# A change to a kernel

A Trainium2 kernel in raw Bass. Each change is traced through the code before it is run; then its result is given, and at the end why.

## The inputs

From the reference program:

~~~python
D_MODEL = 1024
BATCH = 1
SEQ = 256
DEPTH = 1
PLE_DIM = 256
HEAD_DIM = 64
FOX_HEADS = 8
RWKV_HEADS = 8
FOX_WIDTH = FOX_HEADS * HEAD_DIM
RWKV_WIDTH = RWKV_HEADS * HEAD_DIM
MIX_WIDTH = FOX_WIDTH + RWKV_WIDTH
Q_BLOCK = 128
DECAY_LORA = 64
ICLR_LORA = 64
GATE_LORA = 128
FOX_IN = 4 * FOX_WIDTH + FOX_HEADS
RWKV_IN = 3 * RWKV_WIDTH + DECAY_LORA + ICLR_LORA + GATE_LORA
IN_WIDTH = FOX_IN + RWKV_IN
FOX_SPLIT_IDX = (FOX_WIDTH, 2 * FOX_WIDTH, 3 * FOX_WIDTH, 4 * FOX_WIDTH)
RWKV_SPLIT_IDX = (RWKV_WIDTH, 2 * RWKV_WIDTH, 3 * RWKV_WIDTH,
                  3 * RWKV_WIDTH + DECAY_LORA, 3 * RWKV_WIDTH + DECAY_LORA + ICLR_LORA)
N_EXPERTS = 32
TOP_K = 4
EXPERT_FF = 1024
SWIGLU_LIMIT = 7.0
SWIGLU_ALPHA = 1.702
MOE_BLOCK = 256
NORM_EPS = 1e-6
GN_EPS = 64e-5
kernel_name = "fox_rwkv7_hybrid_moe_ple_block"
~~~

The reference program's inputs, by name, type and shape:

~~~text
x: float32 [1, 256, 1024]
p: float32 [1, 1, 256, 256]
mix_norm: float32 [1, 1024]
w_in: float32 [1, 1024, 3848]
fox_f_bias: float32 [1, 8]
fox_q_norm: float32 [1, 64]
fox_k_norm: float32 [1, 64]
rwkv_mu: float32 [1, 1792]
rwkv_w0: float32 [1, 512]
rwkv_w2: float32 [1, 64, 512]
rwkv_a0: float32 [1, 512]
rwkv_a2: float32 [1, 64, 512]
rwkv_g2: float32 [1, 128, 512]
rwkv_k_k: float32 [1, 512]
rwkv_k_a: float32 [1, 512]
rwkv_r_k: float32 [1, 8, 64]
rwkv_ln_w: float32 [1, 512]
rwkv_ln_b: float32 [1, 512]
w_out: float32 [1, 1024, 1024]
moe_norm: float32 [1, 1024]
w_router: float32 [1, 1024, 32]
b_router: float32 [1, 32]
w_gu: float32 [1, 32, 1024, 2048]
b_gu: float32 [1, 32, 2048]
w_down: float32 [1, 32, 1024, 1024]
b_down: float32 [1, 32, 1024]
ple_norm: float32 [1, 1024]
w_ple_gate: float32 [1, 1024, 1024]
w_ple_proj: float32 [1, 256, 1024]
final_norm: float32 [1024]
~~~

## The kernel

This version passes the check below. Parts that the changes do not touch are left out, as marked.

~~~python
from contextlib import ExitStack
import concourse.bass as bass
from concourse import mybir
F32 = mybir.dt.float32
F16 = mybir.dt.float16
I32 = mybir.dt.int32
ALU = mybir.AluOpType
ACT = mybir.ActivationFunctionType
AX = mybir.AxisListType
P = 128
D = 1024
SEQ = 256
TB = SEQ // P
KD = D // P
PLE = 256
HD = 64
NHEAD = 8
NJ = NHEAD * HD // P
# ... lines 19 to 29 left out
SLOTS = 64
NCH = SEQ // SLOTS
NITEM = NE + SEQ * TOPK // SLOTS
IW = NITEM + 1
NSLOT = 6
PW = 512
FAR = 1000.0
PLACE = (8, 9, 0, 1, 2, 10, 3, 6, 11, 7, 4, 5, 12, 13, 14)
NEXTRA = 3
NHALF = 7
PAD = -3.0e38
FOXW, RW0 = NHEAD * HD, 4 * NHEAD * HD + NHEAD
ZP = [(RW0 + 3 * FOXW, 256), (RW0 + FOXW, PW), (RW0, PW), (RW0 + 2 * FOXW, PW),
      (0, PW), (FOXW, PW), (3 * FOXW, PW), (2 * FOXW, PW)]
Z_PIECE = [0] * 2 + [1] * 4 + [2] * 4 + [3] * 4 + [4] * 4 + [5] * 4 + [6] * 4
NZ = len(Z_PIECE)
N_SHIFT = 14
Z_DONE = [2, 6, 10, 14, 18, 22, 26, NZ + 3]
def layout(spec):
    at, out = 0, {}
    for name, n in spec:
        out[name] = (at, at + n)
        at += n
    return out, at
CONST, NCONST = layout([("blk", P), ("inclT", CH), ("strictT", CH), ("m0", CH)]
                       + [(f"m{k}T", CH) for k in range(6)]
                       + [("eye", CH), ("causal", P), ("reset", SEQ), ("tri", P), ("ones", SEQ),
                          ("iota_s", 2 * SLOTS), ("delta", NHEAD), ("iota_i", IW), ("thr", 1), ("fold", NE), ("fold8", NHEAD), ("eval", P),
                          ("far", P)])
PARAM, NPARAM = layout([("mix", KD), ("moe", KD), ("ple", KD), ("mu", N_SHIFT), ("w0", NJ), ("a0", NJ), ("k_k", NJ),
                        ("k_a", NJ), ("r_k", NJ), ("ln_w", NJ), ("ln_b", NJ), ("qn", 1), ("kn", 1), ("fb", 1), ("ident", P)])
# ... lines 61 to 68 stand in the diff
MIX_ORDER += [("x", 0), ("sc", 0), ("u", 0), ("sc", 1), ("d", 0), ("zh", 28), ("z", 28), ("y", 0)]
for _c in range(1, NC):
    MIX_ORDER += [("x", _c), ("pt", _c - 1), ("u", _c), ("o", _c - 1)] + [("sc", _c + 1), ("d", _c)] * (_c < NC - 1) + [("y", _c)]
MIX_ORDER += [("pt", NPAIR - 1), ("o", NPAIR - 1)]
PE_STEPS = ([f"hT{k}" for k in range(KD)] + ["z0", "z1"] + [f"z{n}" for n in range(2, 7)] + ["uwua"]
            + [f"z{n}" for n in range(7, 10)] + ["g", "ssk"] + [f"z{n}" for n in range(10, 18)] + ["bn"])
PE_STEPS += [f"{kind}{n}" for kind, n in MIX_ORDER if kind not in ASIDE]
PE_STEPS += ["var", "xo00", "xo01", "T00", "xo10", "T01", "xo11", "T10", "lt0", "T11", "lg0", "lt1", "lg1", "rank", "pp0", "pp2",
             "rrT", "grT", "count", "pos", "ri", "gi", "ei"]
ON_VECTOR = {"ma": ["at"], "aa": ["aa", "mq1", "cen"], "qsq": ["qsq"], "ffa": ["ffabs"], "fc": ["fc"],
             "qn": ["qn", "ksqf"], "kn": ["kn"]}
ON_SCALAR = {"qss": ["qln"], "kss": ["kln"], "qexp": ["qrs"], "kexp": ["krs"],
             "ff": ["ffh"], "ffe": ["ffe", "ffl"], "fg": ["fg"]}
mixv, mixa = [], []
for kind, n in MIX_ORDER:
    mixv += ON_VECTOR.get(kind, [])
    mixa += ON_SCALAR.get(kind, [])
    if kind == "z":
        mixa += [f"z{n}"]
    elif kind == "q":
        mixv += [f"mq{n + 1}"] * (n < 5) + {3: ["mks"], 5: ["mki"]}.get(n, [])
        mixa += [f"q{n}"] + {1: ["kp"], 2: ["vp"], 4: ["bp"]}.get(n, [])
    elif kind in ("t", "tt"):
        mixv += [f"t{n}"] * (kind == "t") + [f"tt{n}"]
    elif kind == "sc":
        mixv += [f"mx{n}"]
        mixa += [f"p{n}"]
    elif kind == "pt":
        mixv += [f"pr{n}"]
        mixa += [f"pt{n}"]
    elif kind == "o":
# ... lines 100 to 104 left out
    elif kind in ("x", "y"):
        mixa += [f"{kind}{n}"]
DVE_STEPS = (["init", "hn0", "hn1"] + [f"hT{k}" for k in range(0, KD, 2)]
# ... lines 108 to 111 left out
ACT_STEPS = (["ssq0", "rstd0", "ssq1", "rstd1"] + [f"hT{k}" for k in range(1, KD, 2)]
# ... lines 113 to 115 left out
def fox_rwkv7_moe_ple(nc, t, out):
    with ExitStack() as ctx:
# ... lines 118 to 121 left out
        PS = ctx.enter_context(nc.psum_tensor("PS", [P, 8, 512], F32))
        PSF = PS[:, :, :].rearrange("p b n -> p (b n)")
        ring = sb("ring", [P, NSLOT, KD * PW])
        con = sb("con", [P, NCONST])
        prm = sb("prm", [P, NPARAM])
        xq = sb("xq", [P, TB * D])
        hT = sb("hT", [P, KD, SEQ])
        B = sb("B", [P, 15, D])
# ... lines 130 to 134 left out
        wff = sb("wff", [P, KD, NHEAD])
        wr = sb("wr", [P, KD, NE])
        brt = sb("brt", [P, NE])
        S = sb("S", [P, 2, NJ * HD])
# ... lines 139 to 163 left out
        def bank(b, w=512):
            return PS[:, b, 0:w]
        def banks16(b):
            return PSF[:, b * 512:b * 512 + 1024].rearrange("p (g c) -> p g c", g=16)
        def two(b):
            return PSF[:, b * 512:b * 512 + 1024]
        xs = xq[:, :].rearrange("p (b d) -> p b d", b=TB)
        QT = xq[:, 0:D].rearrange("p (j t) -> p j t", j=NJ)
        KT = xq[:, D:2 * D].rearrange("p (j t) -> p j t", j=NJ)
        scale_x = [B[:, PLACE[b], 0:P] for b in range(TB)]
        AR = B[:, PLACE[10]:PLACE[10] + 2, :].rearrange("p a n -> p (a n)").rearrange("p (g s c) -> p g s c", g=16, s=2)
        rzf = rz[:, :, :].rearrange("p a b -> p (a b)")[:, 0:1024]
        att = [a[:, 0:768].rearrange("p (h n) -> p h n", h=2) for a in (rzf, lora)]
        attT = flat(1)[:, 0:768]
        mixT = hT
        PP = B[:, 12, :].rearrange("p (b n) -> p b n", b=TB)
        extra = [B[:, 4 * a:4 * a + 4, :].rearrange("p a n -> p (a n)") for a in range(NEXTRA)]
        h2T = B[:, 12:14, :].rearrange("p a n -> p (a n)").rearrange("p (k t) -> p k t", k=KD)
        wgate = ring[:, 3:5, :]
        gfin = ring[:, 5, 0:D]
        gate, junk = ring[:, 0, 0:2 * D], ring[:, 1, :]
        wproj0 = hT[:, :, :].rearrange("p a b -> p (a b)")[:, 0:2 * PW].rearrange("p (k n) -> p k n", k=2)
        wproj1 = B[:, 13, 0:PW], B[:, 13, PW:2 * PW]
        centre = XU[:, 0, 0:CH]
        pTt = XU[:, :, :].rearrange("p a n -> p (a n)").rearrange("p (k t) -> p k t", k=2)
        ht2 = hT[:, :, :].rearrange("p a b -> p (a b)")
        dead = CONST["blk"][0]
        bdn = con[:, dead:dead + PW]
        early = (B[:, 13, 0:PW], B[:, 13, PW:2 * PW], LZ[:, :, :].rearrange("p a b -> p (a b)"),
                 con[:, dead + PW:dead + 2 * PW], FG[:, 2:4, :].rearrange("p a b -> p (a b)"), stash[:, 8 * PW:9 * PW])
        kept = stash[:, 0:8 * PW]
        NEARLY, KEPT_ITEM = len(early), 17
        e_g, e_s, e_l, e_act = (ht2[:, 512 * a:512 * a + 512] for a in range(4))
        fv2 = FV[:, :, :].rearrange("p a b -> p (a b)")
# ... lines 198 to 204 stand in the diff
        GTs = rzf[:, 512:768]
        LT = [rzf[:, 512 + b * P:512 + (b + 1) * P] for b in range(TB)]
        OHB = rzf[:, 768:768 + SLOTS]
        ysb = B[:, 14, 0:512]
        Xg = B[:, 14, 512:1024]
        LG = S[:, 1, 0:72].rearrange("p (b e) -> p b e", b=TB)
        LGR = S[:, 1, 72:144].rearrange("p (b e) -> p b e", b=TB)
        TOP = S[:, 1, 144:160].rearrange("p (b n) -> p b n", b=TB)
        CK = LZ[:, :, :].rearrange("p a b -> p (a b)")[:, 0:3 * P]
        SCORES = (6, 0, 6, 0)
        STATE_X, STATE_U, STATE_D, STATE_Y = (4 * 512 + SEQ * n for n in (0, 1, 0, 2))
        R = S[:, 0, :].rearrange("p (s e) -> p s e", e=NE)
        RR = aT.rearrange("p (s e) -> p s e", e=NE)
        RRT, GRT = lora[:, 0:SEQ], lora[:, SEQ:2 * SEQ]
        SEL4 = lora[:, 2 * SEQ:3 * SEQ].rearrange("p (b n) -> p b n", b=TB)
        OH = lora[:, 768:768 + IW]
        EF = lora[:, 848:848 + IW]
        s_x = [sem(f"x{b}_landed") for b in range(TB)]
        s_prm = sem("parameters_landed")
        s_in = sem("constants_landed")
        s_aux = sem("small_weights_landed")
        s_slot = [sem(f"slot{i}_landed") for i in range(NSLOT)]
        s_bd = sem("b_down_landed")
        s_x2 = sem("x_again_landed")
        s_bt = sem("expert_bias_landed")
        s_we = [sem(f"expert_piece{q}_landed") for q in range(6)]
        s_odd = [sem(f"odd_expert_piece{q}_landed") for q in range(3, 6)]
        s_early = sem("kept_item_first_rows_landed")
        s_kept = sem("kept_item_second_piece_landed")
        s_ple = sem("layer_projection_landed")
# ... lines 235 to 238 left out
        s_dve = sem("vector_steps_done")
        s_act = sem("scalar_steps_done")
# ... lines 241 to 253 left out
        s_glu = sem("glu_clamped")
        s_sig = sem("glu_sigmoid_done")
        s_eact = sem("expert_activation_done")
        s_atp = sem("activation_transposed")
        s_aT = sem("transposed_activation_in_sbuf")
        s_ysb = sem("expert_output_in_sbuf")
        s_scat = sem("expert_output_added")
        s_tpe = sem("tail_tensor_steps_done")
        s_tdve = sem("tail_vector_steps_done")
        s_tact = sem("tail_scalar_steps_done")
        s_out = sem("output_stored")
        def value(names):
            return {n: i + 1 for i, n in enumerate(names)}
        pe_at = value(PE_STEPS)
        dve_at, act_at = value(DVE_STEPS), value(ACT_STEPS)
        TPE_STEPS = ["s0", "s1", "pl1", "t00", "t01", "t10", "gate0", "t11", "gate1", "gate2", "gate3", "gate4"]
        TDVE_STEPS = ["x300", "x301", "hT00", "x310", "x311", "hT10", "half0", "half1",
                      "gp0", "x40", "gp1", "x41", "part0", "out00", "out01", "gp2", "x42", "gp3", "x43", "gain10", "sum1", "part1",
                      "gp4", "x44", "sq4", "out11"]
        TACT_STEPS = ["hT01", "sq00", "sq01", "ln0", "rstd0", "hT11", "sq10", "sq11", "ln1", "rstd1", "gate0", "sq0",
                      "gate1", "sq1", "lnA", "rstdA", "gate2", "sq2", "gate3", "sq3", "gate4", "lnB", "rstdB", "out10"]
        tpe_at, tdve_at, tact_at = value(TPE_STEPS), value(TDVE_STEPS), value(TACT_STEPS)
        tables = {"dve": (DVE_STEPS, s_dve), "act": (ACT_STEPS, s_act), "pe": (PE_STEPS, s_pe),
                  "tdve": (TDVE_STEPS, s_tdve), "tact": (TACT_STEPS, s_tact), "tpe": (TPE_STEPS, s_tpe)}
        done = dict.fromkeys(tables, 0)
        def finish(ins, who, name):
            names, s = tables[who]
            assert names[done[who]] == name, (who, names[done[who]], name)
            done[who] += 1
            ins.then_inc(s, 1)
        block = ctx.enter_context(nc.Block())
# ... lines 285 to 296 stand in the diff
                    sp.dma_start(lora[:, :], t["lora"]).then_inc(s_aux, 16)
                    sp.dma_start(wff[:, :, :], t["wff"].rearrange("p (k n) -> p k n", k=KD)).then_inc(s_aux, 16)
                    sp.dma_start(wr[:, :, :], t["wr"].rearrange("p (k n) -> p k n", k=KD)).then_inc(s_aux, 16)
                    sp.dma_start(brt[:, :], t["brt"]).then_inc(s_aux, 16)
            def first_item(q):
                sp.dma_start(ring[:, q, :], t["we"][0, q]).then_inc(s_we[q], 16)
            def after(n):
                sp.wait_ge(s_pe, pe_at[f"z{n}"])
            after(1)
            piece(6, t["wz6"], PW)
            after(5)
            piece(7, t["wz7"], PW)
            after(9)
            first_item(2)
            after(13)
            first_item(3)
            sp.dma_start(kept, t["we"][KEPT_ITEM, 1]).then_inc(s_kept, 16)
            after(17)
            sp.dma_start(ring[:, 4, :], t["wo"][0]).then_inc(s_slot[4], 16)
            after(21)
            sp.dma_start(ring[:, 5, :], t["wo"][1]).then_inc(s_slot[5], 16)
            after(23)
            first_item(0)
            after(NZ + 2)
            first_item(1)
            sp.wait_ge(s_pe, pe_at[f"sc{NPAIR - 1}"])
            sp.dma_start(xq[:, :], t["x"]).then_inc(s_x2, 16)
            sp.wait_ge(s_pe, pe_at[f"y{NC - 1}"])
            for a in range(2):
                sp.dma_start(extra[a], t["we"][1, 3 + a]).then_inc(s_odd[a], 16)
            sp.wait_ge(s_dve, dve_at[f"o{NPAIR - 1}"])
# ... lines 328 to 339 left out
            sp.dma_start(extra[2], t["we"][1, 5]).then_inc(s_odd[2], 16)
# ... lines 341 to 346 left out
            def place(q, odd):
                return extra[q - 3] if odd and q >= 3 else ring[:, q, :]
            def landed(q, odd):
                return s_odd[q - 3] if odd and q >= 3 else s_we[q]
            half = KD * PW // 2
# ... lines 352 to 393 left out
            in_turn(2 * EARLY + 2, False, range(3))
            in_turn(2 * EARLY + 3, True)
            with sp.Fori(EARLY, KEPT_ITEM // 2 - 2) as p:
                in_turn(2 * p + 4, False)
                in_turn(2 * p + 5, True)
            in_turn(KEPT_ITEM - 1, False)
            in_turn(KEPT_ITEM, True, kept_item=True)
            sp.wait_ge(s_used, 6 * KEPT_ITEM + 1)
            for k in range(2):
                sp.dma_start(wproj1[k], t["wproj"][1, :, k * PW:(k + 1) * PW]).then_inc(s_ple1, 16)
            with sp.Fori(KEPT_ITEM // 2 - 1, pairs) as p:
                in_turn(2 * p + 4, False)
                in_turn(2 * p + 5, True)
            for q in range(2):
                sp.wait_ge(s_used, 12 * last_pair + (q + 4))
                sp.dma_start(wgate[:, q, :], t["wgate"][q]).then_inc(s_gate[q], 16)
            sp.wait_ge(s_used, 12 * last_pair + 6)
            sp.dma_start(gfin, t["gfin"]).then_inc(s_gf, 16)
            def store(b, q):
                sp.dma_start(out[:, b, q * PW:(q + 1) * PW], xs[:, b, q * PW:(q + 1) * PW]).then_inc(s_out, 16)
            sp.wait_ge(s_tdve, tdve_at["out00"])
            store(0, 0)
            sp.wait_ge(s_tdve, tdve_at["out01"])
            store(0, 1)
            sp.wait_ge(s_tact, tact_at["out10"])
            store(1, 0)
            sp.wait_ge(s_tdve, tdve_at["out11"])
            store(1, 1)
            sp.wait_ge(s_out, 16 * 4)
        @block.tensor
        def _(pe):
# ... lines 425 to 430 stand in the diff
                pe.wait_ge(s_dve, dve_at[f"hn{b}"])
                for k in range(KD):
# ... lines 433 to 443 stand in the diff
                        pe.wait_ge(s_act, act_at["kln"])
                    elif n > NZ:
                        pe.wait_ge(s_act, act_at["kln"])
                        pe.wait_ge(s_act, act_at[f"z{NZ - 3}"])
                piece = Z_PIECE[n] if n < NZ else 7
                first = n >= NZ or n == 0 or Z_PIECE[n - 1] != piece
                if first and n != NZ:
                    pe.wait_ge(s_slot[piece % NSLOT], 16 * (piece // NSLOT + 1))
                if n == NZ:
                    pe.wait_ge(s_aux, 64)
                width = ZP[piece][1]
                w = ring[:, piece % NSLOT, 0:KD * width].rearrange("p (k c) -> p k c", k=KD)
# ... lines 456 to 461 stand in the diff
                        rows = slice(NE * (k % 4), NE * (k % 4) + NE)
                        four = wff[:, k // 4 * 4:k // 4 * 4 + 4, :].rearrange("p k n -> p (k n)")
                        mm = pe.matmul(PS[rows, z_bank(n), 0:SEQ], four, hT[:, k, :], start=(k < 4), stop=(k >= 4))
                    else:
                        b = n - NZ - 1
                        mm = pe.matmul(bank(z_bank(n)), hT[:, k, b * P:(b + 1) * P], w[:, k, :], **flags)
                if 1 in halves:
                    fin(mm, f"z{n}")
            def sums(b0, src, name):
                for j in range(NJ):
                    mm = pe.matmul(PS[:, b0 + j // 2, (j % 2) * SEQ:(j % 2 + 1) * SEQ], blk, src[:, j, :],
                                   start=True, stop=True)
                fin(mm, name)
            for n in range(7):
                z(n)
            pe.wait_ge(s_act, act_at["lz"])
            pe.wait_ge(s_aux, 64)
            for j in range(NJ):
                cols = slice((j % 2) * SEQ, (j % 2 + 1) * SEQ)
                pe.matmul(PS[:, 4 + j // 2, cols], lora[0:64, j * P:(j + 1) * P], LZ[0:64, 0, :], start=True, stop=True)
                mm = pe.matmul(PS[:, 6 + j // 2, cols], lora[64:P, j * P:(j + 1) * P], LZ[64:P, 0, :],
                               start=True, stop=True)
            fin(mm, "uwua")
            for n in range(7, 10):
                z(n)
            pe.wait_ge(s_act, act_at["swaa"])
            for j in range(NJ):
                mm = pe.matmul(PS[:, 4 + j // 2, (j % 2) * SEQ:(j % 2 + 1) * SEQ],
                               lora[:, FOXW + j * P:FOXW + (j + 1) * P], LZ[:, 1, :], start=True, stop=True)
            fin(mm, "g")
# ... lines 492 to 512 left out
            pe.wait_ge(s_act, act_at["nk"])
            sums(6, b4(7), "bn")
            def columns(i, k, bit):
                return lambda rows, g: level_half(i, k, bit)[rows, g]
            def ar(s):
                return lambda rows, g: AR[rows, g, s, :]
            def masked(rows, g):
                return lora[rows, g * CH:(g + 1) * CH]
            def matrices(kind):
                if kind == "ma":
                    pe.wait_ge(s_act, act_at["g"])
                    pe.wait_ge(s_dve, dve_at["tildes"])
                    fin(per_head((4, blocks(4), ar(0), 1), (6, blocks(4), ar(1), 0)), "ma0")
                elif kind == "aa":
                    pe.wait_ge(s_dve, dve_at["at"])
                    fin(per_head((4, ar(0), blocks(4), 1), (6, blocks(4), ar(0), 0)), "aa0")
                elif kind == "ff":
                    pe.wait_ge(s_act, act_at[f"z{NZ}"])
                    fin(pe.matmul(PS[0:NHEAD, z_bank(NZ), SEQ:2 * SEQ], c_("fold8"), ff4, start=True, stop=True), "ff0")
                elif kind == "qss":
                    pe.wait_ge(s_dve, dve_at["qsq"])
                    pe.wait_ge(s_act, act_at["z21"])
                    sums(0, rzf.rearrange("p (j t) -> p j t", j=NJ), "qss0")
                elif kind == "kss":
                    pe.wait_ge(s_dve, dve_at["ksqf"])
                    pe.wait_ge(s_dve, dve_at["mks"])
                    sums(2, rzf.rearrange("p (j t) -> p j t", j=NJ), "kss0")
            def level(kind, k):
                if kind == "q":
                    pe.wait_ge(s_dve, dve_at[f"mq{k}"])
                    if k > 1:
                        pe.wait_ge(s_dve, dve_at[f"tt{k - 1}"])
                    beside = ()
                    if k == 1:
                        beside = ((4, blocks(1), eye, 0),)
                    elif k == 2:
                        pe.wait_ge(s_act, act_at["ffh"])
                        pe.wait_ge(s_dve, dve_at["cen"])
                        beside = ((2, blocks(2), centred, 0),)
                    elif k == 3:
                        pe.wait_ge(s_act, act_at["vp"])
                        beside = ((2, blocks(1), ar(0), 0),)
                    elif k == 4:
                        pe.wait_ge(s_act, act_at["kp"])
                        pe.wait_ge(s_dve, dve_at["tt3"])
                        beside = ((4, blocks(4), eye, 0),)
                    elif k == 5:
                        pe.wait_ge(s_act, act_at[f"z{NZ - 1}"])
                        beside = ((0, blocks(1), ar(1), 0),)
                    fin(per_head((6, masked, blocks(8), 1), *beside), f"q{k}")
                elif kind == "t":
                    pe.wait_ge(s_act, act_at[f"q{k}"])
                    fin(per_head((6, blocks(14), columns(q_at(k), k, 0), 1), (7, blocks(q_at(k)), columns(14, k, 1), 0), n=CH // 2), f"t{k}")
                else:
                    pe.wait_ge(s_act, act_at[f"q{k}"])
                    fin(per_head((7, blocks(q_at(k)), columns(14, k, 1), 0), n=CH // 2), f"tt{k}")
            def heads(kind, j):
                both = [(2 * j + h2, slice(64 * h2, 64 * h2 + 64)) for h2 in range(2)]
                if kind == "sc":
                    b0 = SCORES[j]
                    if j == 0:
                        pe.wait_ge(s_dve, dve_at["fc"])
                        pe.wait_ge(s_dve, dve_at["kn"])
                        pe.wait_ge(s_act, act_at["q5"])
                    elif j == 1:
                        pe.wait_ge(s_dve, dve_at["mki"])
                    for h2, (h, rows) in enumerate(both):
                        r = slice(rows.start, rows.start + 8)
                        a = CONST["delta"][0] + h
                        pe.matmul(PS[:, b0 + h2, 0:3 * P], con[r, a:a + 1].to_broadcast([8, P]), CK[r, :],
                                  start=True, stop=False, skip_group_check=True)
# ... lines 584 to 588 left out
                elif kind == "pt":
                    pe.wait_ge(s_dve, dve_at[f"pr{j}"])
                    if j == 0:
                        pe.wait_ge(s_act, act_at[f"z{NZ + 1}"])
                        pe.wait_ge(s_act, act_at[f"z{NZ + 2}"])
# ... lines 594 to 599 left out
                else:
                    pe.wait_ge(s_act, act_at[f"pt{j}"])
# ... lines 602 to 607 left out
            def state(kind, c):
# ... lines 609 to 623 left out
                if kind == "x":
                    if c == 0:
                        pe.wait_ge(s_dve, dve_at[f"tt{max(LEVELS)}"])
                        pe.wait_ge(s_act, act_at["bp"])
                    else:
                        pe.wait_ge(s_dve, dve_at[f"s{c - 1}"])
                    mm = both(STATE_X, [(ar_(0), of(S, c % 2)), (blk_(2), blk_(3))])
                elif kind == "u":
                    pe.wait_ge(s_act, act_at[f"x{c}"])
# ... lines 633 to 636 left out
                else:
                    pe.wait_ge(s_dve, dve_at[f"u{c}"])
                    if c:
                        pe.wait_ge(s_act, act_at[f"y{c - 1}"])
                    mm = both(STATE_Y, [(of(S, c % 2), ar_(1)), (of(XU, 1), blk_(12)), (blk_(3), blk_(13))])
                fin(mm, f"{kind}{c}")
            for kind, n in MIX_ORDER:
                if kind == "zh":
                    z(n, halves=(0,))
                elif kind == "z":
                    z(n, halves=(1,) if ("zh", n) in MIX_ORDER else (0, 1))
# ... lines 648 to 655 left out
            def w_out(b, q, ks):
                w = ring[:, 4 + q, :].rearrange("p (k c) -> p k c", k=KD)
                for k in ks:
                    mm = pe.matmul(bank(2 * q + b), mixT[:, k, b * P:(b + 1) * P], w[:, k, :],
                                   start=(k == 0), stop=(k == KD - 1))
                return mm
            fox, rwkv = range(NJ), range(NJ, KD)
            pe.wait_ge(s_dve, dve_at[f"o{NPAIR - 1}"])
            pe.wait_ge(s_slot[4], 32)
            w_out(0, 0, fox)
            pe.wait_ge(s_dve, dve_at["vsq"])
            sums(6, b4(1), "var")
            pe.wait_ge(s_slot[5], 32)
            w_out(0, 1, fox)
            w_out(1, 0, fox)
            w_out(1, 1, fox)
            def x_transposes(b, q):
                pe.wait_ge(s_dve, dve_at[f"xo{b}{q}"])
                for k in range(4):
                    a = (4 * q + k) * P
                    mm = pe.transpose(PS[:, 4 + 2 * b + q, k * P:(k + 1) * P], xs[:, b, a:a + P], ident)
                fin(mm, f"T{b}{q}")
            def logits(b, ks):
                for k in ks:
                    rows = slice(NE * (k % 4), NE * (k % 4) + NE)
                    mm = pe.matmul(PS[rows, b, 0:P], wr[:, k, :], h2T[:, k, b * P:(b + 1) * P], start=(k < 4), stop=(k >= 4))
                return mm
            def folded(b):
                pe.wait_ge(s_dve, dve_at[f"lt{b}"])
                fin(pe.matmul(PS[:, b, P:P + NE], LT[b], c_("fold"), start=True, stop=True), f"lg{b}")
            pe.wait_ge(s_dve, dve_at["mix"])
            fin(w_out(0, 0, rwkv), "xo00")
            fin(w_out(0, 1, rwkv), "xo01")
            x_transposes(0, 0)
            fin(w_out(1, 0, rwkv), "xo10")
            x_transposes(0, 1)
            fin(w_out(1, 1, rwkv), "xo11")
# ... lines 693 to 705 stand in the diff
                if k == 1:
                    fin(mm, f"pp{2 * b}")
            def project_late(b, k):
                mm = pe.matmul(bank(6 + b), pTt[:, k, b * P:(b + 1) * P], wproj1[k], start=(k == 0), stop=(k == 1))
                if b == 1 and k == 1:
                    finish(mm, "tpe", "pl1")
            pe.wait_ge(s_dve, dve_at["sel0"])
            pe.matmul(PS[:, 4, 0:NE], c_("tri"), R[:, 2, :], start=True, stop=True)
            pe.matmul(PS[:, 4, NE:2 * NE], c_("ones")[:, 0:P], R[:, 2, :], start=True, stop=False)
            pe.wait_ge(s_ple, 32)
            project(0, 0)
            pe.wait_ge(s_dve, dve_at["sel1"])
            fin(pe.matmul(PS[:, 4, NE:2 * NE], c_("tri"), R[:, 3, :], start=False, stop=True), "rank")
            project(0, 1)
            def rows4(i):
                return RR[:, i:i + 4, :].rearrange("p a b -> p (a b)")
            def overflow_rows():
                pe.wait_ge(s_act, act_at["pp2"])
                pe.wait_ge(s_dve, dve_at["rr"])
                for b in range(TB):
                    mm = pe.transpose(PS[:, 2, b * P:(b + 1) * P], rows4(4 * b), ident)
                fin(mm, "rrT")
                for b in range(TB):
                    mm = pe.transpose(PS[:, 3, b * P:(b + 1) * P], rows4(8 + 4 * b), ident)
                fin(mm, "grT")
                for b in range(TB):
                    mm = pe.matmul(PS[:, 5, 0:1], SEL4[:, b, :], c_("ones")[:, 0:1], start=(b == 0), stop=(b == 1))
                fin(mm, "count")
            def overflow_places():
                pe.wait_ge(s_dve, dve_at["valid"])
                fin(pe.matmul(PS[:, 0, 0:1], c_("tri"), col[:, 20:21], start=True, stop=True), "pos")
            def overflow_tables():
                pe.wait_ge(s_dve, dve_at["oh"])
                pe.wait_ge(s_act, act_at["grT"])
# ... lines 740 to 754 left out
            def gather(n):
                pe.wait_ge(s_sel, n)
                for b in range(TB):
                    for h in range(2):
                        mm = pe.matmul(PS[64 * h:64 * h + 64, 6, :], PM[:, b, :], xs[:, b, 512 * h:512 * h + 512],
# ... lines 760 to 780 left out
            def product(i, odd, q, bank_, lhs, first, kept_item=False, behind=False, halved=False, front=None):
                weights = extra[q - 3] if odd and q >= 3 else ring[:, q, :]
# ... lines 783 to 794 left out
                elif odd:
                    pe.wait_ge(s_odd[q - 3], 8 * i + 8)
# ... lines 797 to 889 left out
            def last_transposes(b, q):
                pe.wait_ge(s_tdve, tdve_at[f"x3{b}{q}"])
                for k in range(4):
                    a = (4 * q + k) * P
                    mm = pe.transpose(PS[:, 4 + q, k * P:(k + 1) * P], xs[:, b, a:a + P], ident)
                finish(mm, "tpe", f"t{b}{q}")
            def gates(b, q, ks, c0=0, c1=PW):
                w = wgate[:, q, :].rearrange("p (k c) -> p k c", k=KD)
                for k in ks:
                    mm = pe.matmul(PS[:, 2 * q + b if c0 == 0 else 4, 0:c1 - c0], hT[:, k, b * P:(b + 1) * P], w[:, k, c0:c1],
                                   start=(k == 0), stop=(k == KD - 1))
# ... lines 901 to 911 left out
            finish(gates(0, 1, range(KD)), "tpe", "gate1")
            pe.wait_ge(s_tdve, tdve_at["hT10"])
            pe.wait_ge(s_tact, tact_at["hT11"])
            finish(gates(1, 0, range(KD)), "tpe", "gate2")
            finish(gates(1, 1, range(KD), 0, 256), "tpe", "gate3")
            finish(gates(1, 1, range(KD), 256, 512), "tpe", "gate4")
        @block.scalar
        def _(act):
# ... lines 920 to 929 left out
            act.wait_ge(s_dve, dve_at["init"])
            def inverse_root(dst, ss, bias):
                link(act.activation(dst, ss, ACT.Ln, bias=bias, scale=1.0 / D))
                return act.activation(dst, dst, ACT.Exp, scale=-0.5)
            act.preload_act_table_set("natural_log_exp_and_others")
            for b in range(TB):
                act.wait_ge(s_x[b], 16)
                fin(act.activation(hT[:, 4 * b:4 * b + 4, :].rearrange("p a b -> p (a b)"), xs[:, b, :], ACT.Square,
                                   accum_out=col[:, b:b + 1]), f"ssq{b}")
                act.wait_ge(s_act, act_at[f"ssq{b}"])
                fin(inverse_root(col[:, 4 + b:5 + b], col[:, b:b + 1], eps), f"rstd{b}")
            act.preload_act_table_set("sigmoid_and_others")
            act.wait_ge(s_prm, 16)
            for k in range(1, KD, 2):
                pe_done(f"hT{k}")
                fin(act.activation(hT[:, k, :], bank(k, SEQ), ACT.Copy, scale=p_("mix", k)), f"hT{k}")
            def z(n):
# ... lines 947 to 955 left out
                elif n < NZ:
                    fin(act.activation(FG[:, n - 22, :], bank(n % 4, SEQ), ACT.Copy), f"z{n}")
                elif n == NZ:
                    fin(act.activation(ff4, bank(z_bank(n), SEQ), ACT.Copy), f"z{n}")
                else:
                    act.wait_ge(s_dve, dve_at["fc"])
                    fin(act.activation(FV[:, n - NZ - 1, :], bank(z_bank(n)), ACT.Copy, scale=0.5), f"z{n}")
# ... lines 963 to 966 left out
            fin(act.activation(LZ[:, 1, :], LZ[:, 1, :], ACT.Sigmoid), "lz")
            z(6)
            pe_done("uwua")
            for j in range(NJ):
                cols = slice((j % 2) * SEQ, (j % 2 + 1) * SEQ)
                act.activation(b4(3)[:, j, :], PS[:, 4 + j // 2, cols], ACT.Sigmoid, bias=p_("w0", j))
                ins = act.activation(b4(4)[:, j, :], PS[:, 6 + j // 2, cols], ACT.Sigmoid, bias=p_("a0", j))
            fin(ins, "swaa")
            for n in range(7, 10):
                z(n)
            act.wait_ge(s_dve, dve_at["kmax"])
            link(act.activation(flat(7), flat(7), ACT.Ln, scale=2.0 ** 30))
            fin(act.activation(flat(7), flat(7), ACT.Exp, scale=-0.5, bias=epsc[:, 2:3]), "nk")
            act.wait_ge(s_dve, dve_at["scan"])
            act.activation(flat(3), flat(3), ACT.Exp, scale=-DECAY)
            act.activation(flat(9), flat(8), ACT.Exp, scale=-DECAY)
            fin(act.activation(flat(8), flat(8), ACT.Exp, scale=DECAY), "exps")
            pe_done("g")
            fin(act.activation(flat(5), two(4), ACT.Copy), "g")
            for n in range(10, 18):
                z(n)
            def rsqrt(dst, src, eps_col):
                link(act.activation(dst, src, ACT.Ln, bias=eps_col, scale=1.0 / HD))
                return act.activation(dst, dst, ACT.Exp, scale=-0.5)
            for kind, n in MIX_ORDER:
                if kind == "z":
                    z(n)
                elif kind == "ff":
                    pe_done("ff0")
                    fin(act.activation(tmp8[:, 0, :], PS[0:NHEAD, z_bank(NZ), SEQ:2 * SEQ], ACT.Identity,
# ... lines 997 to 1014 stand in the diff
                    pe_done(f"q{n}")
                    fin(act.activation(flat(q_at(n)), two(6), ACT.Copy), f"q{n}")
                    if n == 1:
                        fin(act.activation(flat(7), two(4), ACT.Copy), "kp")
                    elif n == 2:
                        fin(act.activation(flat(3), two(2), ACT.Copy), "vp")
                    elif n == 4:
                        fin(act.activation(flat(6), two(4), ACT.Copy), "bp")
                elif kind == "sc":
                    act.wait_ge(s_dve, dve_at[f"mx{n}"])
                    b0, m = SCORES[n], 16 * (n % 2)
                    for h2 in range(2):
                        act.activation(att[n % 2][:, h2, 0:P], PS[:, b0 + h2, 0:P], ACT.Exp,
                                       bias=col[:, m + h2:m + h2 + 1], accum_out=col[:, m + 4 + h2:m + 5 + h2])
                        ins = act.activation(att[n % 2][:, h2, P:3 * P], PS[:, b0 + h2, P:3 * P], ACT.Exp,
                                             bias=col[:, m + 2 + h2:m + 3 + h2], accum_out=col[:, m + 6 + h2:m + 7 + h2])
                    fin(ins, f"p{n}")
                elif kind == "pt":
                    pe_done(f"pt{n}")
                    if n:
                        pe_done(f"o{n - 1}")
                    fin(act.activation(attT, PSF[:, 1024:1024 + 6 * P], ACT.Copy), f"pt{n}")
                elif kind == "x":
                    pe_done(f"x{n}")
                    fin(act.activation(XU[:, 0, :], PSF[:, STATE_X:STATE_X + SEQ], ACT.Copy), f"x{n}")
                elif kind == "y":
                    pe_done(f"y{n}")
                    fin(act.activation(b4(8)[:, :, n * CH:(n + 1) * CH],
                                       PSF[:, STATE_Y:STATE_Y + SEQ].rearrange("p (j t) -> p j t", j=NJ), ACT.Copy), f"y{n}")
            act.preload_act_table_set("natural_log_exp_and_others")
            pe_done("var")
            fin(rsqrt(flat(1), two(6), epsc[:, 1:2]), "gsd")
            def squares_x(b, q):
                act.wait_ge(s_dve, dve_at[f"xo{b}{q}"])
                spare = (ysb, Xg, xT, rzf[:, 0:512])[2 * b + q]
                fin(act.activation(spare, xs[:, b, 512 * q:512 * q + 512],
# ... lines 1051 to 1055 left out
            def rms(b):
                act.wait_ge(s_dve, dve_at[f"half{b}"])
                act.wait_ge(s_act, act_at[f"sq{b}1"])
# ... lines 1059 to 1078 left out
            act.wait_ge(s_act, act_at["pp0"])
# ... lines 1080 to 1103 left out
            def transposed(b):
                act.wait_ge(s_tpe, tpe_at[f"t{b}1"])
                for k in range(4, KD):
                    ins = act.activation(hT[:, k, b * P:(b + 1) * P], PS[:, 5, (k - 4) * P:(k - 3) * P], ACT.Copy,
                                         scale=p_("ple", k))
                fin_t(ins, f"hT{b}1")
                for q in range(2):
                    act.wait_ge(s_tdve, tdve_at[f"x3{b}{q}"])
                    square(f"sq{b}{q}", 2 * b + q, xs[:, b, q * PW:(q + 1) * PW], PW * (2 * b + q))
            def root(name, dst, ss, bias):
                fin_t(act.activation(dst, ss, ACT.Ln, bias=bias, scale=1.0 / D), f"ln{name}")
                act.wait_ge(s_tact, tact_at[f"ln{name}"])
                fin_t(act.activation(dst, dst, ACT.Exp, scale=-0.5), f"rstd{name}")
            def gated(g, b, c0, c1, bank_, at):
                act.wait_ge(s_tpe, tpe_at[f"gate{g}"])
                fin_t(act.activation(gate[:, b * D + c0:b * D + c1], PS[:, bank_, at:at + c1 - c0],
                                     ACT.Sigmoid, scale=col[:, 4 + b:5 + b]), f"gate{g}")
            def squared(g, b, c0, c1):
                act.wait_ge(s_tdve, tdve_at[f"x4{g}"])
                square(f"sq{g}", 20 + g, xs[:, b, c0:c1], 4 * PW + (PW * g if g < 3 else 3 * PW))
            transposed(0)
            act.preload_act_table_set("natural_log_exp_and_others")
# ... lines 1126 to 1132 left out
            act.preload_act_table_set("sigmoid_and_others")
# ... lines 1134 to 1138 left out
            act.preload_act_table_set("natural_log_exp_and_others")
# ... lines 1140 to 1142 left out
            act.preload_act_table_set("sigmoid_and_others")
# ... lines 1144 to 1148 left out
            act.preload_act_table_set("natural_log_exp_and_others")
# ... lines 1150 to 1153 left out
            fin_t(act.activation(xs[:, 1, 0:PW], xs[:, 1, 0:PW], ACT.Copy, scale=col[:, 15:16]), "out10")
        @block.vector
        def _(v):
# ... lines 1157 to 1166 left out
            def act_done(name):
                v.wait_ge(s_act, act_at[name])
# ... lines 1169 to 1176 left out
            fin(v.memset(S[:, :, :], 0.0), "init")
# ... lines 1178 to 1181 left out
            for k in range(0, KD, 2):
                pe_done(f"hT{k}")
                fin(v.tensor_scalar(hT[:, k, :], bank(k, SEQ), p_("mix", k), None, ALU.mult), f"hT{k}")
# ... lines 1185 to 1231 left out
            def normalise(off, name, scale, step):
                link(tt(xq[:, off:off + D], xq[:, off:off + D], rzf, ALU.mult))
                fin(v.tensor_scalar(xq[:, off:off + D], xq[:, off:off + D], p_(name), scale, ALU.mult, ALU.mult), step)
# ... lines 1235 to 1241 left out
            for kind, n in MIX_ORDER:
                if kind == "ffa":
# ... lines 1244 to 1247 left out
                elif kind == "qsq":
                    act_done("z17")
                    fin(tt(rzf, xq[:, 0:D], xq[:, 0:D], ALU.mult), "qsq")
                elif kind == "fc":
# ... lines 1252 to 1255 left out
                    fin(v.tensor_copy(CK[64:72, :], CK[0:8, :]), "fc")
                elif kind == "qn":
                    act_done("qrs")
                    normalise(0, "qn", HD ** -0.5, "qn")
                    fin(tt(rzf, xq[:, D:2 * D], xq[:, D:2 * D], ALU.mult), "ksqf")
                elif kind == "kn":
                    act_done("krs")
                    normalise(D, "kn", 1.0, "kn")
                elif kind == "ma":
# ... lines 1265 to 1267 left out
                elif kind == "aa":
# ... lines 1269 to 1272 left out
                    fin(tt(b16(14), b16(14), bc("eye"), ALU.add), "aa")
# ... lines 1274 to 1311 left out
                elif kind == "d":
# ... lines 1313 to 1315 left out
                    link(tt(S[:, (n + 1) % 2, :], PSF[:, STATE_D:STATE_D + SEQ], S[:, n % 2, :], ALU.add))
                    nxt = S[:, (n + 1) % 2, :].rearrange("p (j n) -> p j n", j=NJ)
# ... lines 1318 to 1321 left out
            fin(tt(wr[:, :, :], wr[:, :, :], prm[:, a:a + KD].unsqueeze(2).to_broadcast([P, KD, NE]), ALU.mult), "wr")
# ... lines 1323 to 1333 left out
            def add_mix(b, q):
                pe_done(f"xo{b}{q}")
                dst = xs[:, b, q * 512:(q + 1) * 512]
# ... lines 1337 to 1341 left out
            def half_mean(b):
                act_done(f"sq{b}0")
                fin(v.tensor_scalar(col[:, 6 + b:7 + b], col[:, 2 * b:2 * b + 1], 1.0 / D, EPS, ALU.mult, ALU.add), f"half{b}")
# ... lines 1345 to 1379 left out
            def gathered_turned(n):
                a = PARAM["moe"][0]
                v.wait_ge(s_xtp, n)
                tt(xT.rearrange("p (c h s) -> p c h s", c=4, h=2), bank(6).rearrange("p (c h s) -> p c h s", c=4, h=2),
                   prm[:, a:a + KD].rearrange("p (h c) -> p c h", h=2).unsqueeze(3).to_broadcast([P, 4, 2, SLOTS]),
# ... lines 1385 to 1473 left out
            def add_experts(b, q):
                v.wait_ge(s_tpe, tpe_at[f"s{b}"])
                dst = xs[:, b, q * PW:(q + 1) * PW]
                fin_t(tt(dst, bank(2 * q + b), dst, ALU.add), f"x3{b}{q}")
            def last_turned(b):
                v.wait_ge(s_tpe, tpe_at[f"t{b}0"])
                a = PARAM["ple"][0]
                fin_t(tt(hT[:, 0:4, b * P:(b + 1) * P], bank(4).rearrange("p (k t) -> p k t", k=4),
                         prm[:, a:a + 4].unsqueeze(2).to_broadcast([P, 4, P]), ALU.mult), f"hT{b}0")
# ... lines 1483 to 1488 left out
            for b in range(TB):
                v.wait_ge(s_tact, tact_at[f"sq{b}0"])
                fin_t(v.tensor_scalar(col[:, 12 + b:13 + b], col[:, 2 * b:2 * b + 1], 1.0 / D, EPS, ALU.mult, ALU.add), f"half{b}")
            def gated(g, b, c0, c1):
                sig = gate[:, b * D + c0:b * D + c1]
# ... lines 1494 to 1497 left out
                fin_t(tt(xs[:, b, c0:c1], xs[:, b, c0:c1], sig, ALU.add), f"x4{g}")
            def apply_gain(b, q, name):
                dst = xs[:, b, q * PW:(q + 1) * PW]
                fin_t(tt(dst, dst, gfin[:, q * PW:(q + 1) * PW], ALU.mult), name)
            def scaled(b, q, name):
                dst = xs[:, b, q * PW:(q + 1) * PW]
# ... lines 1504 to 1508 left out
            fin_t(v.tensor_scalar(col[:, 18:19], col[:, 20:21], 1.0 / D, EPS, ALU.mult, ALU.add), "part0")
# ... lines 1510 to 1519 left out
            fin_t(v.tensor_scalar(col[:, 19:20], col[:, 19:20], 1.0 / D, EPS, ALU.mult, ALU.add), "part1")
            gated(4, 1, 768, 1024)
            last = xs[:, 1, 768:1024]
# ... lines 1523 to 1554 left out
def kernel(**inputs):
# ... lines 1556 to 1589 left out
    dn = a["w_down"][0].reshape(NE, 2, 4, P, D).transpose(0, 1, 3, 2, 4).reshape(NE, 2, P, 4 * D)
# ... lines 1591 to 1600 left out
    out = nc.dram_tensor("out_0", (SEQ, D), F32, kind="ExternalOutput").ap()
    fox_rwkv7_moe_ple(nc, t, out.rearrange("(b p) d -> p b d", p=P))
    r = run(nc, [arrays], core_ids=[0])
    return r.results[0]["out_0"].reshape(1, SEQ, D)
~~~

## The check

Each version is built for the chip and then run in the instruction-level simulator with its race detector on. The run must end, and the outputs must be finite and agree with the reference within bounds. A version can fail by a data race, a semaphore race, a deadlock, NaN or inf, wrong values, a read of memory that it has not written, or a refusal by the build. The simulator fills memory that was never written with NaN and refuses most reads of bytes that still belong to an earlier tile.

## Change 1, to the kernel above

~~~diff
--- before.py
+++ after.py
@@ -61,8 +61,8 @@
 NPAIR = NHEAD // 2
 LEVELS = range(1, 6)
 ASIDE = ("zh", "qsq", "ffa", "fc", "qn", "kn", "ffe", "qexp", "kexp", "fg")
-MIX_ORDER = [("z", 18), ("z", 19), ("ma", 0), ("z", 20), ("aa", 0), ("z", 21), ("z", 22),
-             ("q", 1), ("z", 26), ("qsq", 0), ("t", 1), ("ff", 0), ("ffa", 0), ("ffe", 0), ("qss", 0), ("fc", 0),
+MIX_ORDER = [("z", 18), ("z", 19), ("ma", 0), ("z", 20), ("aa", 0), ("z", 21), ("z", 26), ("zh", 22),
+             ("q", 1), ("ff", 0), ("qsq", 0), ("z", 22), ("ffa", 0), ("ffe", 0), ("t", 1), ("qss", 0), ("fc", 0),
              ("q", 2), ("qexp", 0), ("zh", 24), ("t", 2), ("qn", 0), ("z", 24), ("q", 3), ("zh", 25), ("t", 3), ("z", 25),
              ("q", 4), ("kss", 0), ("kexp", 0), ("t", 4), ("kn", 0), ("zh", 23), ("q", 5), ("z", 23), ("fg", 0), ("tt", 5),
              ("zh", 27), ("z", 27)]
@@ -198,7 +198,7 @@
         tmp8 = fv2[0:8, 0:768].rearrange("p (s t) -> p s t", s=3)
         ff4 = fv2[:, 768:1024]
         def z_bank(n):
-            return 2 if n == NZ + 2 else n % 4
+            return 3 if n == NZ else 2 if n == NZ + 2 else n % 4
         xT, aT = fv2[:, 0:512], fv2[:, 512:1024]
         PM = rzf[:, 0:TB * SLOTS].rearrange("p (b t) -> p b t", b=TB)
         PG = rzf[:, 128:128 + 2 * TB * SLOTS].rearrange("p (b t) -> p b t", b=TB)
@@ -285,12 +285,13 @@
         @block.sync
         def _(sp):
             sp.dma_start(xs[:, 0, :], t["x"][:, 0:D]).then_inc(s_x[0], 16)
+            sp.dma_start(xs[:, 1, :], t["x"][:, D:2 * D]).then_inc(s_x[1], 16)
             sp.dma_start(prm[:, :], t["prm"]).then_inc(s_prm, 16)
-            sp.dma_start(xs[:, 1, :], t["x"][:, D:2 * D]).then_inc(s_x[1], 16)
             def piece(n, src, cols):
                 sp.dma_start(ring[:, n % NSLOT, 0:KD * cols], src).then_inc(s_slot[n % NSLOT], 16)
-            sp.wait_ge(s_x[0], 16)
             for n in range(NSLOT):
+                if n < TB:
+                    sp.wait_ge(s_x[n], 16)
                 piece(n, t[f"wz{n}"], ZP[n][1])
                 if n == 1:
                     sp.dma_start(con[:, :], t["con"]).then_inc(s_in, 16)
@@ -425,6 +426,9 @@
             def fin(mm, name):
                 finish(mm, "pe", name)
             blk = c_("blk")
+            pe.wait_ge(s_dve, dve_at["init"])
+            for _ in range(12):
+                pe.matmul(PS[:, 7, 0:P], S[:, 0, 0:P], S[:, 1, 0:P], start=True, stop=True)
             pe.wait_ge(s_prm, 16)
             for b in range(TB):
                 pe.wait_ge(s_x[b], 16)
@@ -433,11 +437,9 @@
                     mm = pe.matmul(PS[:, k, b * P:(b + 1) * P], xs[:, b, k * P:(k + 1) * P], scale_x[b], start=True, stop=True)
                     if b == TB - 1:
                         fin(mm, f"hT{k}")
-            pe.wait_ge(s_act, act_at[f"hT{KD - 1}"])
-            pe.wait_ge(s_dve, dve_at[f"hT{KD - 2}"])
             def z(n, halves=(0, 1)):
                 if n >= 4 and 0 in halves:
-                    pe.wait_ge(s_act, act_at[f"z{n - 4}"])
+                    pe.wait_ge(s_act, act_at[f"z{NZ - 7 if n == NZ else n - 4}"])
                     if n in (NZ - 2, NZ - 1):
                         pe.wait_ge(s_act, act_at["qln"])
                     elif n == NZ - 3:
@@ -456,6 +458,10 @@
                 at = (n - Z_PIECE.index(piece)) * P if n < NZ else 0
                 for k in range(4 * halves[0], 4 * halves[-1] + 4):
                     flags = dict(start=(k == 0), stop=(k == KD - 1))
+                    if n == 0 and k % 2:
+                        pe.wait_ge(s_act, act_at[f"hT{k}"])
+                    elif n == 0:
+                        pe.wait_ge(s_dve, dve_at[f"hT{k}"])
                     if n < NZ:
                         mm = pe.matmul(bank(z_bank(n), SEQ), w[:, k, at:at + P], hT[:, k, :], **flags)
                     elif n == NZ:
@@ -693,13 +699,14 @@
             x_transposes(1, 0)
             pe.wait_ge(s_dve, dve_at["T01"])
             fin(logits(0, range(KD)), "lt0")
-            pe.wait_ge(s_odd[0], 16)
             x_transposes(1, 1)
             folded(0)
             pe.wait_ge(s_act, act_at["T10"])
             logits(1, fox)
             pe.wait_ge(s_act, act_at["T11"])
             fin(logits(1, rwkv), "lt1")
+            pe.wait_ge(s_odd[0], 16)
+            pe.matmul(PS[:, 5, 0:SEQ], extra[0][:, 0:P], extra[0][:, 0:SEQ], start=True, stop=True)
             folded(1)
             def project(b, k):
                 mm = pe.matmul(bank(2 + b), pTt[:, k, b * P:(b + 1) * P], wproj0[:, k, :], start=(k == 0), stop=(k == 1))
@@ -997,18 +1004,18 @@
                                        bias=p_("fb")[0:NHEAD, :]), "ffh")
                 elif kind == "ffe":
                     act.wait_ge(s_dve, dve_at["ffabs"])
-                    act.preload_act_table_set("exp_and_others")
+                    act.preload_act_table_set("natural_log_exp_and_others")
                     fin(act.activation(tmp8[:, 1, :], tmp8[:, 1, :], ACT.Exp, scale=-1.0), "ffe")
                     act.wait_ge(s_act, act_at["ffe"])
                     fin(act.activation(tmp8[:, 1, :], tmp8[:, 1, :], ACT.Ln, bias=1.0), "ffl")
                 elif kind == "fg":
+                    act.preload_act_table_set("exp_and_others")
                     act.wait_ge(s_act, act_at[f"z{NZ - 3}"])
                     fin(act.activation(FG[:, :, :], FG[:, :, :], ACT.Tanh, scale=0.5), "fg")
                 elif kind in ("qss", "kss"):
                     pe_done(f"{kind}0")
                     fin(act.activation(rzf, two(0 if kind == "qss" else 2), ACT.Ln, bias=eps, scale=1.0 / HD), f"{kind[0]}ln")
                 elif kind in ("qexp", "kexp"):
-                    act.preload_act_table_set("exp_and_others")
                     act.wait_ge(s_act, act_at[f"{kind[0]}ln"])
                     fin(act.activation(rzf, rzf, ACT.Exp, scale=-0.5), f"{kind[0]}rs")
                 elif kind == "q":
~~~

### Trace

1. Hunks, in order.
 - MIX_ORDER: z26 moves ahead of q1. z22 is split: "zh" 22 runs before q1 and its second half after ff. t1 moves after z22 and ffe. This touches PSUM banks 0 to 7 and the s_pe, s_act and s_dve numbering.
 - z_bank: bank 3 for n == NZ, formerly 26 % 4 = 2.
 - SP: x[1] is loaded before prm; pieces 0 and 1 wait on s_x[0] and s_x[1].
 - PE: 12 matmuls of S into bank 7 after "init".
 - PE: the two waits on all of hT go, and z0 waits per k. z26 waits for ACT z19.
 - PE tail: the s_odd[0] wait moves, and a matmul of extra[0] goes into bank 5.
 - ACT: table preloads at ffe, fg and qexp/kexp.

2. Constants. `Z_PIECE` has 2 + 6*4 = 26 entries, so NZ = 26. z26 is the forget product, z22 to z25 are piece 6, and z27 and z28 are FV. Banks: z18 2, z19 3, z20 0, z21 1, z22 2, z23 3, z26 now 3.

3. SP hunk. s_x[0], s_x[1] and s_prm each still receive one 16, and each wait names a DMA issued earlier. Piece 0 goes at s_x[0] >= 16 and piece 1 at s_x[1] >= 16; nothing on PE is needed for either. No cycle.

4. Warm-up matmuls. `pe.wait_ge(s_dve, dve_at["init"])` follows `fin(v.memset(S[:, :, :], 0.0), "init")`, so both operands are written. S is [P, 2, 256], and 0:P lies inside. Bank 7 is next written by the hT transposes with k = 7 on the same engine, and the Trainium skill says matmuls complete in program order. No reader of bank 7 exists before hT7. S is next written by the "d" steps, long after PE steps that DVE follows. Sound.

5. Removed hT waits. Do z0 to z3 overwrite banks 0 to 3 while ACT or DVE still reads hT sums there? z0 writes bank 0 first at k = 0, after `dve_at["hT0"]`, the reader of bank 0. At k = 1 it waits ACT hT1, and so on to k = 7, ACT hT7. z1 starts after k = 6 and k = 7 were waited for, so banks 1, 2 and 3 are drained and every hT column is written. The per-k waits replace the block fully.

6. z26 in bank 3. Its new wait is `z{NZ - 7}` = z19, the previous holder of bank 3. s_aux >= 64 still guards wff. ff0 writes bank 3, columns 256 to 511, after `act_at["z26"]`, the copy to ff4; the cleared bits harm nothing, as z26's sum is complete. ACT "ffh" reads ff0. The next bank 3 writer is q2's side product, which waits for "ffh". Bank 3 holds.

7. z22 halves. "zh" 22 waits ACT z18 and slot 0 >= 32, then runs k = 0 to 3 in bank 2. q1 uses banks 6, 7 and 4, 5; ff0 uses bank 3. Nothing clears bank 2 bits between the halves, and k = 4 to 7 then accumulate. `fin` is only in the second half, and "zh" is in ASIDE, so the names agree. SP's first_item(0) into slot 0 waits for z23, still the last of piece 6.

8. Who frees bank 2 after z22? The ACT list from the new order runs: z18, z19, z20, z21, z26, q1, kp, ffh, z22, ffe, ffl, qln, ... Formerly z22 stood before q1. ACT's z22 is `act.activation(FG[:, n - 22, :], bank(n % 4, SEQ), ACT.Copy)`, a read of bank 2.

9. The next bank 2 writer on PE. After z22 come t1 (waits ACT q1; banks 6, 7), qss0 (waits DVE qsq and ACT z21; banks 0, 1), then q2. q2's `beside = ((2, blocks(2), centred, 0),)` fills banks 2 and 3, confirmed by `flat(3), two(2)` for "vp". Its waits are DVE mq2, DVE tt1, ACT ffh and DVE cen.
 ACT ffh is now one step before z22, so it does not cover z22's read. qss0's z21 does not either.

10. Could DVE carry the order? The DVE list: at, aa, mq1, cen, mq2, qsq, ffabs, t1, tt1, fc, mq3. qsq waits `act_done("z17")`. The waits of ffabs, mq2, t1 and tt1 are left out; by dataflow ffabs needs ffh, and t1 and tt1 need PE t1, none of which reads FG or bank 2. fc, which needs ffl (after z22), comes after tt1, and q2 waits only up to tt1. So on the printed lines nothing orders ACT's z22 read of bank 2 before PE's q2 write. In the version before, both `act_at["q1"]` in t1 and "ffh" in q2 implied z22.
 The Trainium skill on PSUM says hardware does not arbitrate a TensorE write against a ScalarE read of one bank and quadrant; it raises a collision. Timing would usually let ACT finish first, but that is luck, and a race detector looks for the ordering.

11. Remaining places: bank 0 and 1. qss0 waits z21, which covers z20. z24 (bank 0) and z25 (bank 1) still wait qln, and z23 waits kln; ACT order puts z22 and ffh before both.

12. Cycle check. ACT ffh needs ff0, which needs ACT z26; PE z22 needs only ACT z18; ffe needs ffabs, which needs ffh; q2 needs tt1 from t1. All run forward; no deadlock.

13. Bank 5 filler. T01 sits in bank 5 (4 + 2*0 + 1). DVE "T01" is waited for before logits(0), so the bank is drained. extra[0] has landed by s_odd[0] >= 16. The later "count" matmul has start on its first product. x_transposes(1,1) and logits read nothing of extra[0]. Clean.

14. Tables. natural_log_exp holds exp and ln, so ffe, ffl, qln, qrs, kln and krs are served; exp_and_others, loaded before the Tanh, holds tanh and serves the later score Exps. Copy and Identity are filler in every set. Values stand.

15. Weighing: the one fault is step 10, an unordered pair on PSUM bank 2, ACT's z22 copy against PE's q2 side product. Only a wait in the left-out lines could close it, and no dataflow asks for one. The expected result is a data race report; wrong values would need an unlucky schedule.

Verdict before the run: it fails with a data race (chance of passing: 12 in 100).

### Result

The version failed with a data race.

~~~text
PsumBankConflict: PSUM bank conflict (core 0): PE WRITE(PS) and the earlier Activation READ(PS) both use PSUM bank 2, partitions 0-31, and nothing orders them: the earlier instruction is Activation instruction #53 and engine PE is only synchronized with Activation instructions through #52.
Prior Instruction I-3774 : ACT Activation wait:S[tensor_steps_done]>=40 out=[dt.float32@FG_set:[[1024, 128], [1, 256]]] in=[dt.float32@PS_set+1024:[[4096, 128], [1, 256]], 0, 1, 0] func=ActivationFunctionType.Copy  update:S[scalar_steps_done]++1
Current Instruction I-1443 :  PE Matmult out=[dt.float32@PS_set+1024:[[4096, 64], [1, 64]]] in=[dt.float32@XU_set:[[512, 64], [1, 64]], dt.float32@B_set:[[15360, 64], [1, 64]]] start_tensor_calc=True stop_tensor_calc=True tile_size=(64, 64) tile_position=(0, 0) 
~~~

## Trying a fix

Step 10 found this fault. `tensor_steps_done` >= 40 is z22, so Activation #53 is its bank 2 copy into `FG`; PE's write from `XU` is q2's `centred` product, covered only through #52, `ffh`. Q2 has to wait for ACT's z22, whose later count also covers `ffh`.

~~~diff
--- before.py
+++ after.py
@@ -553,5 +553,5 @@
                         beside = ((4, blocks(1), eye, 0),)
                     elif k == 2:
-                        pe.wait_ge(s_act, act_at["ffh"])
+                        pe.wait_ge(s_act, act_at["z22"])
                         pe.wait_ge(s_dve, dve_at["cen"])
                         beside = ((2, blocks(2), centred, 0),)
~~~

The scalar list places z22 just after `ffh`, so one wait orders both the bank 2 copy and the bank 3 read before q2. ACT's z22 needs only PE's z22, already issued ahead of t1 and q2, so no cycle arises and no count changes. The new z26 place, the bank 5 product and left-out vector waits run or matter later and could hide a second fault, but the printed waits around them look complete. Chance of passing: 86 in 100.

The patched version passed the check.

The pass confirms that the z22 wait orders the copy before q2; the patched version was not run on a chip. It cures the fault and keeps every hunk, giving up only q2's overlap with that copy. The forecast's "The new z26 place, the bank 5 product and left-out vector waits run or matter later" is false for z26: it precedes q1, so it had run before the failing q2. No run tested the other hunks alone.

## Why change 1 failed

The Trainium skill's page on PSUM decides: two engines on one bank and 32-partition quadrant must be kept apart, and the chip does not arbitrate. Before the change z22 preceded both q1 and "ffh" in the scalar order, so t1's wait and q2's wait each covered its read. On a chip a matmul write that overlaps the ScalarE read raises a collision and mostly corrupts the read; that was not run.

The trace in hindsight. The forecast of a data race was right. Steps 8 to 10 decided it, and they hold. Step 10 left open whether a left-out vector wait closed the pair; the message settles that, since no order existed. One step is false: step 12 says "PE z22 needs only ACT z18", but both halves also wait for `s_slot[0]` at 32, as step 7 states for the first half; the no-deadlock finding is unaffected. The pass of the patched version is consistent with the closed steps on banks 3 and 5, the warm-up matmuls and the table sets, in the simulator alone.

To carry over. When a step is moved later in a shared order list, find each wait on another engine that used to imply it by count, and check that the next conflicting access on another engine, here the next write of its PSUM bank, is still ordered after it, by its own wait or by a chain of waits through other engines.
